# Normalised SSD and gated-linear-attention block with gated branches and output projection

A Trainium2 kernel in Tile, and a series of changes to it. Each change is traced through the code, then its result is given.

For each block of 512 tokens, generators queued by `begin` and advanced by `step` interleave projections on the PE with the SSD and GLA scans. Weights and activations are split into a high and a low F32R part, and `accum` forms each product from three matmuls in PSUM. A list `order` of (stage, pair, product), its entries from `NEARLY` on after `first.close()`, runs the gate, branch and output matrices, with the seven products of `PS` per pair spread over banks of `pj`, `pt` and `pc`. `out_stage` adds the residual, gathers row sums of squares in `ssf` tiles, scales the rows and stores them. Semaphores follow from recorded accesses; in the final loop `tc.manual_schedule` pins SP to the written order, and PE too for the last `2 * len(PS)` entries.

## The kernel

This version passes the check below. Parts that the changes do not touch are left out, as marked.

~~~python
from contextlib import ExitStack, nullcontext
import concourse.bass as bass
import concourse.tile as tile
from concourse import mybir
from concourse._compat import with_exitstack
F32 = mybir.dt.float32
F32R = mybir.dt.float32r
BF16 = mybir.dt.bfloat16
U8 = mybir.dt.uint8
AF = mybir.ActivationFunctionType
ALU = mybir.AluOpType
P = 128
D = 1024
KT = 8
META = 16
BLK = 512
NCH = BLK // P
SG = 4
GH = 4
NH = 16
EPS = 1e-6
NWR = 3
NSQ = 5
NT4 = 5
NACT = 8
NC1 = 8
NAS = 6
LATE_G = 2
LEVELS = (64, 32, 16, 8, 4, 2)
NMSK = len(LEVELS) + 1
QSCALE = 128.0 ** -0.5
ITEMP = 1.0 / 16.0
T_SSD = 0
T_GLA = 16
T_GATE = 32
@with_exitstack
def trunk_kernel(ctx: ExitStack, tc: tile.TileContext, xm, xmt, w_feat, w_tok, w_zm, w_br, w_o,
                 cf32, cmsk, pvec, fnw, hvec, gw2, out):
    nc = tc.nc
    seq = xm.shape[0] - META
    nblk = seq // BLK
    cnt = [0]
    def mk(pool, shape, dt, tag, **kw):
        cnt[0] += 1
        return pool.tile(shape, dt, tag=tag, name=f"{tag}_{cnt[0]}", **kw)
    base = ctx.enter_context(tc.tile_pool(name="base", bufs=1))
    wdram = ctx.enter_context(tc.tile_pool(name="wdram", bufs=1, space=bass.MemoryType.DRAM))
    dpool = ctx.enter_context(tc.tile_pool(name="dpool", bufs=2, space=bass.MemoryType.DRAM))
    mhalf = base.tile([P, 4], F32, name="mhalf")
    nc.vector.memset(mhalf, -0.5)
    def left(name):
        return wdram.tile([P, BLK], F32, tag=name, name=name, bufs=1)
    u_left = [[left(f"u_{b}_{kt}") for kt in range(KT)] for b in range(nblk)]
    y_left = [[[left(f"y{n}_{b}_{kt}") for kt in range(KT)] for b in range(nblk)] for n in range(2)]
    HB = BLK // 2
    UNIT = 2 * BLK
# ... lines 57 to 69 left out
    def new_sums(name):
        return [[wdram.tile([P, 2, BLK], F32, tag=f"{name}_t{i}_{j}", name=f"{name}_t{i}_{j}", bufs=1)
                 for j in range(4)] for i in range(2)]
    def braw_u(s):
        return lambda k, t: u_left[2 * s + t][k]
    def braw_y(n, s):
        return lambda k, t: y_left[n][2 * s + t][k]
    def braw_o(k, t):
        return w_o[t, :, k * BLK:(k + 1) * BLK]
# ... lines 79 to 91 left out
    ueven = ctx.enter_context(tc.tile_pool(name="ueven", bufs=KT))
    inputs = ctx.enter_context(ExitStack())
    spool = inputs.enter_context(tc.tile_pool(name="spool", bufs=2))
    uodd = inputs.enter_context(tc.tile_pool(name="uodd", bufs=KT))
    wpool = inputs.enter_context(tc.tile_pool(name="wpool", bufs=3))
    first = ctx.enter_context(ExitStack())
    def pool1(name, bufs):
        return first.enter_context(tc.tile_pool(name=name, bufs=bufs, side="right"))
    bpool, wk, sm, const = pool1("bpool", 1), pool1("wk", 2), pool1("sm", 4), pool1("const", 1)
    pj = ctx.enter_context(tc.tile_pool(name="pj", bufs=3, space=bass.MemoryType.PSUM))
    pt = ctx.enter_context(tc.tile_pool(name="pt", bufs=3, space=bass.MemoryType.PSUM))
    pc = ctx.enter_context(tc.tile_pool(name="pc", bufs=2, space=bass.MemoryType.PSUM))
    def bank(pool, tag):
        return mk(pool, [P, 512], F32, tag)
    cst = const.tile([P, 4, P], F32, name="cst")
# ... lines 107 to 109 left out
    pv = const.tile([P, 118], F32, name="pv")
# ... lines 111 to 114 left out
    gla_w = pv[:, 96:98]
    gate_b = pv[:, 98:102]
    d_skip = pv[:, 102:118]
    ones_r = const.tile([P, P], F32R, name="ones_r")
    ones = ones_r.bitcast(F32)
    ones_t = mk(wk, [P, P], F32, "bt")
    nc.vector.memset(ones_t, 1.0)
    nc.scalar.activation(ones_r, ones_t, AF.Copy)
    s_ssd = const.tile([P, SG, 256], F32, name="s_ssd")
    s_gla = const.tile([P, GH, 256], F32, name="s_gla")
    tails = const.tile([P, 16, 3], F32, name="tails")
    nc.vector.memset(tails, 0.0)
    kept, unsaved = {}, []
    def load_w(key, src):
        n = src.shape[-1]
        hl = mk(wpool, [P, 2, 512], F32R, "whl", bufs=4)[:, :, :n]
        if key in kept:
            nc.sync.dma_start(hl.bitcast(F32), kept[key])
        else:
            save(2)
            raw = raws.pop(key) if key in raws else load_raw(src)
            nc.scalar.activation(hl[:, 0], raw, AF.Copy)
            nc.gpsimd.tensor_tensor(hl[:, 1], raw, hl[:, 0].bitcast(F32), op=ALU.subtract)
            kept[key] = wdram.tile([P, 2, n], F32, tag="k_" + key, name="k_" + key, bufs=1)
            unsaved.append((kept[key], hl.bitcast(F32)))
        return hl[:, 0], hl[:, 1]
    raws = {}
    def load_raw(src):
        raw = mk(wpool, [P, 512], F32, "wr", bufs=NWR)[:, :src.shape[-1]]
        nc.sync.dma_start(raw, src)
        return raw
    def save(n):
        while len(unsaved) > n:
            nc.sync.dma_start(*unsaved.pop(0))
    def accum(ps, stat, mov, first, last, **kw):
        (sh, sl), (mh, ml) = stat, mov
        nc.tensor.matmul(ps, sh, mh, start=first, stop=False, **kw)
        nc.tensor.matmul(ps, sh, ml, start=False, stop=False, **kw)
        nc.tensor.matmul(ps, sl, mh, start=False, stop=last, **kw)
    def proj_feat(key, src, segs, moving):
        pss = [bank(pj, "pj") for _ in segs]
        for half in range(2):
            h, lo = load_w(f"{key}_{half}", src[:, half * 512:(half + 1) * 512])
            for k4 in range(4):
                kt = half * 4 + k4
                cs = slice(k4 * P, (k4 + 1) * P)
                for ps, (a, n) in zip(pss, segs):
                    accum(ps[:, :n], (h[:, cs], lo[:, cs]), moving(kt, a, n), kt == 0, kt == KT - 1)
        return pss
    def proj_tok(key, src, u, starts, banks, width=256, per=2, sub=None):
        nq = KT // per
        opened = set()
        for q0 in range(0, nq, 2):
            if q0 == nq // 2:
                yield
            ws = [load_w(f"{key}_{q}", src[:, q * per * width:(q + 1) * per * width]) for q in (q0, q0 + 1)]
            for n, ((bk, ps), a) in enumerate(zip(banks, starts)):
                c0 = sub if sub is not None and n >= NCH else 0
                for k2 in range(2 * per):
                    kt = q0 * per + k2
                    h, lo = ws[k2 // per]
                    cs = slice(k2 % per * width + c0, (k2 % per + 1) * width)
                    accum(ps[:, c0:width], tuple(u[kt][:, i, a:a + P] for i in range(2)),
                          (h[:, cs], lo[:, cs]), bk not in opened, kt == KT - 1, skip_group_check=True)
                    opened.add(bk)
    def halves_of(pool, tag):
        bks = [bank(pool, tag) for _ in range(2)]
        return bks, [(i // 2, bks[i // 2][:, i % 2 * 256:(i % 2 + 1) * 256]) for i in range(4)]
    def rstd_of(ssq, n, scale):
        r = mk(sm, [P, 4], F32, "rstd")
        nc.vector.tensor_scalar(r[:, :n], ssq, scale, EPS, op0=ALU.mult, op1=ALU.add)
        nc.gpsimd.tensor_tensor(r[:, :n], r[:, :n], mhalf[:, :n], op=ALU.pow)
        return r
    def split(h, lo, src):
        nc.scalar.activation(h, src, AF.Copy)
        nc.vector.tensor_tensor(lo, src, h.bitcast(F32), op=ALU.subtract)
    def u_tile(b):
        return mk(uodd, [P, 2, BLK], F32R, "uo") if b % 2 else mk(ueven, [P, 2, META + BLK], F32R, "ue")
    def load_u(b):
# ... lines 194 to 196 left out
        u = []
        def rows_load(r0, n, i=None):
            xt = mk(wk, [P, D], F32, "tok4", bufs=NT4) if i is None else mk(spool, [P, META + BLK], F32, "acc")[:, :BLK]
            nc.sync.dma_start(xt[:n], xm[r0:r0 + n, :] if i is None else xm[r0:r0 + n, i * BLK:(i + 1) * BLK])
            return xt
        def rstd_rows(ss, n):
            r = mk(sm, [P, 1], F32, "rs1")
            nc.vector.tensor_scalar(r[:n], ss[:n], 1.0 / D, EPS, op0=ALU.mult, op1=ALU.add)
            nc.gpsimd.tensor_tensor(r[:n], r[:n], mhalf[:n, 0:1], op=ALU.pow)
            return r
        def rows_rstd(r0, n, vector):
            ss = mk(sm, [P, 1], F32, "ss")
            xt = rows_load(r0, n)
            if vector:
                nc.vector.scalar_tensor_tensor(xt[:n], xt[:n], 1.0, xt[:n], op0=ALU.mult, op1=ALU.mult,
                                               accum_out=ss[:n])
            else:
                nc.scalar.activation(xt[:n], xt[:n], AF.Square, accum_out=ss[:n])
            return rstd_rows(ss, n)
# ... lines 216 to 265 left out
    def fetch_u(b):
        next_u[b] = yield from load_u(b)
# ... lines 268 to 270 left out
    hv = const.tile([P, 2, NH], F32, name="hv")
    nc.sync.dma_start(hv, hvec)
    hcw = const.tile([P, 16, 4], F32, name="hcw")
    nc.vector.tensor_scalar(hcw, conv_w, 0.5, None, op0=ALU.mult)
    hcb = const.tile([P, 16], F32, name="hcb")
    nc.vector.tensor_scalar(hcb, conv_b, 0.5, None, op0=ALU.mult)
    hsw = const.tile([P, 8], F32, name="hsw")
    nc.vector.tensor_scalar(hsw, ssd_w, 0.5, None, op0=ALU.mult)
    hgw = const.tile([P, 2], F32, name="hgw")
    nc.vector.tensor_scalar(hgw, gla_w, 0.5, None, op0=ALU.mult)
    nega = const.tile([P, NH], F32, name="nega")
    nc.scalar.activation(nega, hv[:, 1], AF.Exp)
    nc.vector.tensor_scalar(nega, nega, -1.0, None, op0=ALU.mult)
    w2 = const.tile([48, 512], F32R, name="w2")
    msk = const.tile([P, NMSK, P], U8, name="msk")
    def late_constants():
        w2r = mk(wk, [P, META + BLK], F32, "act", bufs=NACT)[:48, :512]
        for i in range(3):
            nc.sync.dma_start(w2r[16 * i:16 * i + 16, :], gw2)
        nc.scalar.activation(w2, w2r, AF.Copy)
        nc.vector.tensor_tensor(w2[32:48], w2r[32:48], w2[32:48].bitcast(F32), op=ALU.subtract)
        mstg = mk(wk, [P, D], F32, "tok4", bufs=NT4)[:, :NMSK * P]
        nc.sync.dma_start(mstg, cmsk)
        nc.vector.tensor_copy(msk.rearrange("p l t -> p (l t)"), mstg)
# ... lines 295 to 317 left out
        def t80(tag):
            return mk(sm, [P, 5, NH], F32, tag, bufs=1)[:, :nck]
# ... lines 320 to 360 left out
    def gates(o):
        m0, tt, chunks, g_all = o.m0, o.tt, o.chunks, o.g_all
        ast = mk(wk, [P, META + BLK], F32R, "act", bufs=NACT)[:48, :tt]
        for a, n in ([(0, META), (m0, BLK)] if m0 else [(0, BLK)]):
            ps = bank(pt, "pt")
            for i, (ca, cn) in enumerate(chunks):
                if a <= ca < a + n:
                    nc.tensor.transpose(ps[:48, ca - a:ca - a + cn], o.alr[:cn, i], ident[:cn, :cn])
            nc.scalar.activation(ast[:, a:a + n], ps[:48, :n], AF.Copy)
            nc.vector.tensor_tensor(ast[:32, a:a + n], ps[:32, :n], ast[:32, a:a + n].bitcast(F32),
                                    op=ALU.subtract)
            nc.scalar.activation(ast[:16, a:a + n], ps[:16, :n], AF.Copy)
        yield
        for h2 in range(0, GH, 2):
            gmt = mk(wk, [P, 2, META + BLK], F32, "tok4", bufs=NT4)
            for h in (h2, h2 + 1):
                gm = gmt[:, h % 2, :tt]
                gb = gate_b[:, h:h + 1]
                for i, (a, n) in enumerate(o.segs_all):
                    ps = bank(*((pt, "pt") if i else (pj, "pj")))
                    nc.tensor.matmul(ps[:, :n], w2[:, h * P:(h + 1) * P], ast[:, a:a + n],
                                     start=True, stop=True)
                    nc.vector.tensor_scalar(gm[:, a:a + n], ps[:, :n], gb, 0.0, op0=ALU.add, op1=ALU.min)
                    nc.scalar.activation(g_all[:, h, a:a + n], ps[:, :n], AF.Abs, bias=gb)
            ga = g_all[:, h2:h2 + 2, :tt]
            nc.scalar.activation(ga, ga, AF.Exp, scale=-1.0)
            nc.scalar.activation(ga, ga, AF.Ln, bias=1.0)
            yield
            for h in (h2, h2 + 1):
                nc.vector.tensor_tensor(gmt[:, h % 2, :tt], gmt[:, h % 2, :tt], g_all[:, h, :tt], op=ALU.subtract)
                for a, n in chunks:
                    nc.vector.tensor_tensor_scan(g_all[:, h, a:a + n], ones[:, :n], gmt[:, h % 2, a:a + n], 0.0,
                                                 op0=ALU.mult, op1=ALU.add)
                yield
    def ssd_proj(o, g):
        m0, tt = o.m0, o.tt
        feats = []
        zs = mk(wk, [P, NCH, 256], F32, "tok4", bufs=NT4)
        if g == 0:
            pss = [bank(*pl) for pl in [(pj, "pj")] * 3 + [(pt, "pt")] + ([(pc, "pc")] if m0 else [])]
            yield from proj_tok("zm", w_zm, o.u, o.starts + [0] * o.ci0, list(enumerate(pss)), 288, 1, 256)
            begin(dt_chain(o, pss[NCH:] + pss[:NCH]))
            done = [(ps[:, :256], zs[:, c]) for c, ps in enumerate(pss[:NCH])]
        else:
            pss, places = halves_of(pj, "pj")
            yield from proj_tok(f"z{g}", w_tok[g], o.u, o.starts, places)
            done = [(ps, zs[:, 2 * r:2 * r + 2].rearrange("p c f -> p (c f)")) for r, ps in enumerate(pss)]
        for ps, dst in done:
            evicted[:] = [nc.scalar.activation(dst, ps, AF.Tanh, scale=0.5)]
            nc.vector.scalar_tensor_tensor(dst, dst, 1.0, ps, op0=ALU.add, op1=ALU.mult)
        yield
        for j in range(4):
            ti = g * 4 + j
            pss = proj_feat(f"s{ti}", w_feat[T_SSD + ti], o.segs_all, o.mov)
            cin = mk(spool, [P, 3 + META + BLK], F32, "cin")
            acc = mk(spool, [P, META + BLK], F32, "acc")[:, :tt]
            nc.scalar.activation(cin[:, 0:3], tails[:, ti, :], AF.Copy)
            for ps, (a, n) in zip(pss, o.segs_all):
                nc.scalar.activation(cin[:, 3 + a:3 + a + n], ps[:, :n], AF.Copy)
                evicted[:] = [nc.scalar.activation(acc[:, a:a + n], ps[:, :n], AF.Identity, scale=hcw[:, ti, 3:4],
                                                   bias=hcb[:, ti:ti + 1])]
            nc.gpsimd.tensor_copy(tails[:, ti, :], cin[:, tt:tt + 3])
            for k in range(3):
                nc.vector.scalar_tensor_tensor(acc, cin[:, k:k + tt], hcw[:, ti, k:k + 1], acc,
                                               op0=ALU.mult, op1=ALU.add)
            f = mk(wk, [P, META + BLK], F32, "act", bufs=NACT)
            nc.scalar.activation(f[:, :tt], acc, AF.Tanh)
            nc.vector.scalar_tensor_tensor(f[:, :tt], f[:, :tt], 1.0, acc, op0=ALU.add, op1=ALU.mult)
            feats.append(f)
            yield
        begin(ssd_scan(o, g, feats, zs))
    cbs, evicted = {}, []
    def behind():
        return tc.issue_after(evicted[-1].ins) if evicted else nullcontext()
    def fetch_cb(o, g, c):
        cbs[g, c] = cb = mk(spool, [P, 4, P], F32, "cb", bufs=3)
        nc.sync.dma_start(cb, o.cumd[4 * g:4 * g + 4, c * P:(c + 1) * P].unsqueeze(0).to_broadcast([P, 4, P]))
    def ssd_scan(o, g, feats, zs):
        m0, ci0 = o.m0, o.ci0
        tkd, tkc, wde, ecu, dec = o.tkd, o.tkc, o.wde, o.ecu, o.dec
        x0, x1, bf, cf = feats
        fetch_cb(o, g, 0)
        yield
        hs = slice(4 * g, 4 * g + 4)
        def hb(t, n):
            return t.unsqueeze(2).to_broadcast([n, 4, 64])
        if m0:
            ps = bank(pt, "pt")
            for j, f in enumerate((x0, x1, bf)):
                nc.tensor.transpose(ps[:META, j * P:(j + 1) * P], f[:, :META], ident)
            xw = mk(wk, [P, 4, 64], F32, "c1", bufs=NC1)
            nc.vector.tensor_tensor(xw[:META], ps[:META, :256].rearrange("p (a c) -> p a c", c=64),
                                    hb(wde[:META, 0, hs], META), op=ALU.mult)
            btm = mk(wk, [P, P], F32, "bt")
            nc.scalar.activation(btm[:META], ps[:META, 256:384], AF.Copy)
        def meta_state():
            ps = bank(pc, "pc")
            nc.tensor.matmul(ps[:, :256], btm[:META], xw[:META].rearrange("p a c -> p (a c)"),
                             start=True, stop=True)
            nc.vector.tensor_copy(s_ssd[:, g], ps[:, :256])
# ... lines 461 to 465 left out
        nc.vector.tensor_tensor(scm, sc.rearrange("p (c t) -> p c t", t=P),
                                tri.unsqueeze(1).to_broadcast([P, NCH, P]), op=ALU.mult)
        yt = mk(wk, [P, NCH, 256], F32, "tok4", bufs=NT4)
        ssq = mk(sm, [P, 4], F32, "ssq")
        held = {}
        def before(c):
            a = m0 + c * P
            ci = ci0 + c
            if c + 1 < NCH:
                fetch_cb(o, g, c + 1)
            cb = cbs.pop((g, c))
            ps = bank(pt, "pt")
            for j, f in enumerate((x0, x1, bf)):
                nc.tensor.transpose(ps[:, j * P:(j + 1) * P], f[:, a:a + P], ident)
            px = ps[:, :256].rearrange("p (h c) -> p h c", c=64)
            xdt = mk(wk, [P, 4, 64], F32, "c1", bufs=NC1)
            nc.vector.tensor_tensor(xdt, px, hb(tkd[:, ci, hs], P), op=ALU.mult)
            xw = mk(wk, [P, 4, 64], F32, "c1", bufs=NC1)
            nc.vector.tensor_tensor(xw, px, hb(wde[:, ci, hs], P), op=ALU.mult)
            nc.vector.tensor_tensor(yt[:, c].rearrange("p (h c) -> p h c", c=64), px,
                                    hb(d_skip[:, hs], P), op=ALU.mult)
            bt = mk(wk, [P, P], F32, "bt")
            nc.scalar.activation(bt, ps[:, 256:384], AF.Copy)
            dm = mk(wk, [P, 4, P], F32, "sq", bufs=NSQ)
            with behind() if o.b == 0 else nullcontext():
                for h in range(4):
                    nc.scalar.activation(dm[:, h], cb[:, h], AF.Relu, scale=-1.0,
                                         bias=tkc[:, ci, 4 * g + h:4 * g + h + 1])
                nc.scalar.activation(dm, dm, AF.Exp, scale=-1.0)
            nc.vector.tensor_tensor(dm, dm, scm[:, c].unsqueeze(1).to_broadcast([P, 4, P]), op=ALU.mult)
            held[c] = xdt, xw, bt, dm
        def after(c):
            a = m0 + c * P
            ci = ci0 + c
            xdt, xw, bt, dm = held.pop(c)
            py = bank(pc, "pc")
            for h in range(4):
                nc.tensor.matmul(py[:, h * 64:(h + 1) * 64], dm[:, h], xdt[:, h], start=True, stop=True)
            nc.tensor.matmul(py[:, 256:512], cf[:, a:a + P], s_ssd[:, g], start=True, stop=True)
            pst = bank(pc, "pc")
            nc.tensor.matmul(pst[:, :256], bt, xw.rearrange("p a c -> p (a c)"), start=True, stop=True)
            sv = s_ssd[:, g].rearrange("p (h c) -> p h c", c=64)
            nc.gpsimd.tensor_tensor(sv, sv, hb(dec[:, ci, hs], P), op=ALU.mult)
            nc.vector.tensor_tensor(s_ssd[:, g], s_ssd[:, g], pst[:, :256], op=ALU.add)
            yo = mk(wk, [P, 4, 64], F32, "c1", bufs=NC1)
            nc.vector.tensor_tensor(yo, py[:, 256:512].rearrange("p (h c) -> p h c", c=64),
                                    hb(ecu[:, ci, hs], P), op=ALU.mult)
            yof = yo.rearrange("p a c -> p (a c)")
            nc.vector.tensor_tensor(yof, yof, py[:, 0:256], op=ALU.add)
            nc.vector.tensor_tensor(yof, yof, yt[:, c], op=ALU.add)
            nc.vector.tensor_tensor(yt[:, c], yof, zs[:, c], op=ALU.mult)
            jk = mk(wk, [P, 256], BF16, "junk", bufs=1)
            nc.scalar.activation(jk, yt[:, c], AF.Square, accum_out=ssq[:, c:c + 1])
        before(0)
        yield
# ... lines 521 to 528 left out
        yield
        r = rstd_of(ssq, 4, 1.0 / 1024)
        for c in range(NCH):
            nc.scalar.activation(yt[:, c], yt[:, c], AF.Identity, scale=r[:, c:c + 1])
        yield
        for j in range(2):
            ps = bank(pt, "pt")
            for c in range(NCH):
                nc.tensor.transpose(ps[:, c * P:(c + 1) * P], yt[:, c, j * P:(j + 1) * P], ident)
            yo = mk(wk, [P, BLK], F32, "gg", bufs=4)
            nc.scalar.activation(yo, ps, AF.Identity, scale=hsw[:, 2 * g + j:2 * g + j + 1])
            nc.scalar.dma_start(y_left[0][o.b][2 * g + j], yo)
    def gla_proj(o, h):
        m0 = o.m0
        t0 = T_GLA + 4 * h
        qs = mk(wk, [P, META + BLK], F32, "act", bufs=NACT)
        ps, = proj_feat(f"g{t0}", w_feat[t0], o.segs_real, o.mov)
        evicted[:] = [nc.scalar.activation(qs[:, :BLK], ps, AF.Copy, scale=QSCALE)]
        yield
        kf = mk(wk, [P, META + BLK], F32, "act", bufs=NACT)
        for ps, (a, n) in zip(proj_feat(f"g{t0 + 1}", w_feat[t0 + 1], o.segs_all, o.mov), o.segs_all):
            evicted[:] = [nc.scalar.activation(kf[:, a:a + n], ps[:, :n], AF.Copy)]
        yield
        vh = mk(wk, [P, NCH, 256], F32R, "tok4", bufs=NT4)
        vl = mk(wk, [P, NCH, 256], F32R, "tok4", bufs=NT4)
        vm = None
        pss, places = halves_of(pj, "pj")
        if m0:
            vm = mk(wk, [P, 256], F32, "c1", bufs=NC1)[:META]
            pv5 = bank(pt, "pt")
            places.append((2, pv5[:, :256]))
        yield from proj_tok(f"v{h}", w_tok[SG + h], o.u, o.starts + [0] * o.ci0, places)
        last, gs = o.b == nblk - 1 and h >= LATE_G, []
        if last:
            begin(gla_scan(o, h, qs, kf, (vh, vl), vm, gs, h == GH - 1))
        if m0:
            nc.scalar.activation(vm, pv5[:META, :256], AF.Copy)
        for r, ps in enumerate(pss):
            split(*[t[:, 2 * r:2 * r + 2].rearrange("p c f -> p (c f)") for t in (vh, vl)], ps)
        yield
        if last and h < GH - 1:
            late_g.append(gla_gates(o, h, gs))
            return
        for gen in late_g:
            yield from gen
        late_g.clear()
        yield from gla_gates(o, h, gs)
        if not last:
            begin(gla_scan(o, h, qs, kf, (vh, vl), vm, gs))
    late_g = []
    def gla_gates(o, h, gs):
        t0 = T_GLA + 4 * h
        for j in range(2):
            ps, = proj_feat(f"g{t0 + 2 + j}", w_feat[t0 + 2 + j], o.segs_real, o.mov)
            gg = mk(wk, [P, BLK], F32, "gg", bufs=4)
            nc.scalar.activation(gg, ps, AF.Tanh, scale=0.5)
            nc.vector.scalar_tensor_tensor(gg, gg, 1.0, ps, op0=ALU.add, op1=ALU.mult)
            gs.append(gg)
            yield
    def gla_scan(o, h, qs, kf, vt, vm, gs, last=False):
        m0, tt = o.m0, o.tt
        gf = o.g_all[:, h, :tt]
# ... lines 591 to 614 left out
            def view(t):
                return t.rearrange("p (b two h) -> p b two h", two=2, h=half)
            def view5(t):
                return t.rearrange("p (r o b two h) -> p r o b two h", o=2, b=npc, two=2, h=half)
# ... lines 619 to 651 left out
        def turn_keys():
            ps = bank(pt, "pt")
            for c in range(NCH):
                nc.tensor.transpose(ps[:, c * P:(c + 1) * P], kd[:, m0 + c * P:m0 + (c + 1) * P], ident)
            kdt.extend(mk(wk, [P, NCH, P], F32R, "kdt", bufs=2) for _ in range(2))
            split(*[t.rearrange("p c t -> p (c t)") for t in kdt], ps)
# ... lines 658 to 675 left out
        def halves(t):
            return t.rearrange("p (r o b two) -> p r o b two", o=2, b=P // 2, two=2)
# ... lines 678 to 758 left out
    def begin(gen):
        begun.append(gen)
    def step():
        running.extend(begun)
        begun.clear()
        for gen in list(running):
            if next(gen, running) is running:
                running.remove(gen)
    def beside_unit(key):
        for j in range(4):
            for c in range(2):
                yield from make_sums(wpool, "wr", NWR, *sums[key], j, c, nc.scalar)
                yield
# ... lines 772 to 801 left out
    def pool2(name, bufs, **kw):
        return ctx.enter_context(tc.tile_pool(name=name, bufs=bufs, reuse_waits="tile", **kw))
# ... lines 804 to 809 left out
    m_left = [[wdram.tile([P, 4, BLK], F32, tag=f"m_{b}_{j}", name=f"m_{b}_{j}", bufs=1) for j in range(2)]
              for b in range(nblk)]
    class Stage:
        def __init__(self, name, key, npairs, araw, fetch, use):
            self.name, self.npairs, self.araw, self.fetch, self.use = name, npairs, araw, fetch, use
            self.braw, self.sums = sums[key]
            self.b, self.braws, self.a, self.araws, self.ps, self.snap = {}, {}, {}, {}, {}, {}
        def load_b(self, p, j):
            src = {1: lambda j: self.braw(j, 0), 2: lambda j: self.braw(4 + j, 0), 3: lambda j: self.braw(4 + j, 1),
                   4: lambda j: self.sums[1][j][:, 1], 5: lambda j: self.sums[0][j][:, 1],
                   6: lambda j: self.sums[1][j][:, 0], 7: lambda j: self.sums[0][j][:, 0]}[p]
            pool, tag, nb = bt_raws.get("all") or bt_raws["early"]
            raw = self.braws[p, j] = mk(pool, [P, BLK], F32, tag, bufs=nb)
            nc.sync.dma_start(raw, src(j))
        def prep_b(self, p, j):
            raw = self.braws[p, j]
            t = u_tile(0)[:, :, :BLK] if p < 3 else mk(bpl[p], [P, 2, BLK], F32R, f"b{p}")
            nc.scalar.activation(t[:, 0], raw, AF.Copy)
            nc.vector.tensor_tensor(t[:, 1], raw, t[:, 0].bitcast(F32), op=ALU.subtract)
            self.b[p, j] = t
        def load_a(self, n):
            def raw(i, j):
                t = mk(rpl, [P, 4, P], F32, "ar", bufs=8)
                nc.sync.dma_start(t, self.araw(n, i, j))
                return t
            self.araws[n] = [raw(0, 0), raw(1, 0), raw(1, 1), raw(0, 1)]
            self.a[n] = {1: self.araws[n][0], 2: self.araws[n][3]}
        def sum_a(self, n):
            a11, a21, a22, a12 = self.araws.pop(n)
            s1, s2, s4 = [mk(rpl, [P, 4, P], F32, "as", bufs=NAS) for _ in range(3)]
            nc.gpsimd.tensor_tensor(s1, a21, a22, op=ALU.add)
            nc.gpsimd.tensor_tensor(s2, s1, a11, op=ALU.subtract)
            nc.gpsimd.tensor_tensor(a21, a11, a21, op=ALU.subtract)
            nc.gpsimd.tensor_tensor(s4, a12, s2, op=ALU.subtract)
            self.a[n].update({3: s4, 4: a22, 5: s1, 6: s2, 7: a21})
        def prep_a(self, n, p):
            src = self.a[n][p]
            t = mk(apl, [P, 2, 4, P], F32R, "a")
            nc.scalar.activation(t[:, 0], src, AF.Copy)
            latest[:] = [nc.vector.tensor_tensor(t[:, 1], src, t[:, 0].bitcast(F32), op=ALU.subtract)]
            self.a[n][p] = t
        def product(self, n, p, early=False):
            key, pool, tag = {1: ("a", pj, "pj"), 6: ("a",) * 3, 5: ("a",) * 3, 3: ("a",) * 3, 2: ("c", pc, "pc"),
                              7: ("b", pt, "pt"), 4: ("b",) * 3}[p]
            if p in (1, 2, 7):
                self.ps[n, key] = bank(pool, tag)
            ps = self.ps[n, key]
            a = self.a[n][p]
            if (self, n, p) == order[-1]:
                for c in (slice(0, HB), slice(HB, BLK)):
                    for j in range(4):
                        bt = self.b[p, j]
                        accum(ps[:, c], (a[:, 0, j], a[:, 1, j]), (bt[:, 0, c], bt[:, 1, c]), False, j == 3,
                              skip_group_check=True)
                    self.use(n, *DONE[p], ps, None, c)
                return
            for j in range(4):
                bt = self.b[p, j]
                accum(ps, (a[:, 0, j], a[:, 1, j]), (bt[:, 0], bt[:, 1]), p in (1, 2, 7) and j == 0, j == 3,
                      skip_group_check=True)
            if p in (1, 6, 5):
                if early and p == 6:
                    return
                self.snapshot(n, p, early)
            if p in DONE:
                key, sn = {2: ("c", 1), 5: ("b", 5), 4: ("b", 6), 3: ("a", None)}[p]
                self.use(n, *DONE[p], self.ps[n, key], self.snap.get((n, sn)))
        def snapshot(self, n, p, early=False):
            sn = (mk(rpl, [P, 4, P], F32, "as", bufs=NAS).rearrange("p k c -> p (k c)") if early
                  else mk(opl, [P, BLK], F32, "sn", bufs=6))
            nc.scalar.activation(sn, self.ps[n, "a"], AF.Copy)
            self.snap[n, p] = sn
    latest, later, order = [], [], []
    DONE = {2: (0, 0), 5: (1, 1), 4: (1, 0), 3: (0, 1)}
    stores = []
    def store(dst, src):
        stores.append((dst, src))
    def io():
        return mk(opl, [P, BLK], F32, "io", bufs=8)
    def total(ps, snap):
        if snap is None:
            return ps
        nc.vector.tensor_tensor(snap, snap, ps, op=ALU.add)
        return snap
    def gate_stage(s):
        def use(n, i, t, ps, snap):
            x = total(ps, snap)
            th = io() if snap is None else snap
            nc.scalar.activation(th, x, AF.Tanh, scale=0.5)
            store(g_left[2 * s + t][2 * n + i], th)
        return Stage(f"gate{s}", ("g", s), 8,
                     lambda n, i, j: w_feat[T_GATE + 2 * n + i, :, j * BLK:(j + 1) * BLK].rearrange(
                         "p (k c) -> p k c", c=P), lambda n, i, t: None, use)
    def branch_stage(s, nb):
        got = {}
        def fetch(n, i, t):
            d, b = 2 * n + i, 2 * s + t
            th = io()
            nc.sync.dma_start(th, g_left[b][nb * 8 + d])
            part = None
            if nb:
                part = io()
                nc.sync.dma_start(part, p_left[b][d])
            got[n, i, t] = th, part
        def use(n, i, t, ps, snap):
            d, b = 2 * n + i, 2 * s + t
            th, part = got.pop((n, i, t))
            x = total(ps, snap)
            nc.vector.scalar_tensor_tensor(th, th, 1.0, x, op0=ALU.add, op1=ALU.mult)
            if nb == 0:
                store(p_left[b][d], th)
            else:
                nc.vector.tensor_tensor(part, part, th, op=ALU.add)
                store(m_left[b][d // 4][:, d % 4], part)
# ... lines 924 to 926 left out
    def out_stage():
        fns, res, ssq, at_once = [], {}, {}, []
        def fetch(n, i, t):
            r0 = (2 * n + i) * P
            r = res[n, i, t] = io()
            nc.sync.dma_start(r, xm[META + r0:META + r0 + P, t * BLK:(t + 1) * BLK])
            if t and len(fns) < 2:
                for hf in range(2):
                    fns.append(mk(opl, [P, BLK], F32, "br", bufs=5))
                    nc.sync.dma_start(fns[hf], fnw[:, hf * BLK:(hf + 1) * BLK].to_broadcast([P, BLK]))
        def use(n, i, t, ps, snap, cols=None):
            r = res[n, i, t]
            if snap is not None and n >= seq // (2 * P) - 2:
                nc.vector.scalar_tensor_tensor(r, snap, 0.5, r, op0=ALU.mult, op1=ALU.add)
            else:
                ps = total(ps, snap)
            first = (n, i) not in ssq
            if first:
                ssq[n, i] = mk(spl, [P, 3], F32, "ssf", bufs=8)
            q = ssq[n, i]
            jk = mk(spl, [P, BLK], BF16, "junk", bufs=1)
            c = cols or slice(0, BLK)
            k = t + (c.start > 0)
            latest[:] = [nc.vector.scalar_tensor_tensor(r[:, c], ps[:, c], 0.5, r[:, c], op0=ALU.mult, op1=ALU.add)]
            nc.scalar.activation(jk[:, c], r[:, c], AF.Square, accum_out=q[:, k:k + 1])
            row = n, i, t
            if row == at_once[-1] or (first and (n, i) in [w[:2] for w in at_once[1:]]):
                if k < 2:
                    nc.vector.tensor_tensor(r[:, c], r[:, c], fns[t][:, c], op=ALU.mult)
                if k == 1 and not first:
                    mean(q)
                if k == 2:
                    last = nc.vector.scalar_tensor_tensor(q[:, 0:1], q[:, 2:3], 1.0 / D, q[:, 0:1],
                                                          op0=ALU.mult, op1=ALU.add)
                    nc.gpsimd.tensor_tensor(q[:, 0:1], q[:, 0:1], mhalf[:, 0:1], op=ALU.pow)
                    with tc.issue_after(last.ins):
                        nc.vector.tensor_tensor(r[:, c], r[:, c], fns[t][:, c], op=ALU.mult)
                    finish(*row)
            elif row in at_once:
                scale(*row)
                finish(*row)
        def mean(q):
            nc.vector.tensor_tensor(q[:, 0:1], q[:, 0:1], q[:, 1:2], op=ALU.add)
            nc.vector.tensor_scalar(q[:, 0:1], q[:, 0:1], 1.0 / D, EPS, op0=ALU.mult, op1=ALU.add)
        def scale(n, i, t):
            q = ssq[n, i]
            mean(q)
            nc.gpsimd.tensor_tensor(q[:, 0:1], q[:, 0:1], mhalf[:, 0:1], op=ALU.pow)
        def finish(n, i, t):
            r0 = (2 * n + i) * P
            q = ssq[n, i][:, 0:1]
            early, late = res[n, i, 1 - t], res[n, i, t]
            if (n, i, t) in at_once[1:]:
                nc.scalar.activation(early, early, AF.Identity, scale=q)
                if (n, i, t) == at_once[-1]:
                    nc.vector.tensor_scalar(late, late, q, None, op0=ALU.mult)
                else:
                    nc.vector.scalar_tensor_tensor(late, late, q, fns[t], op0=ALU.mult, op1=ALU.mult)
# ... lines 985 to 987 left out
            for hf, o in ((1 - t, early), (t, late)):
                store(out[r0:r0 + P, hf * BLK:(hf + 1) * BLK], o)
        def behind(fn, *row):
            with tc.issue_after(latest[0].ins):
                fn(*row)
        for i, (n, p) in enumerate(out_order):
            row = n, *DONE.get(p, (0, 0))
            if p in (3, 4) and i + 4 < len(out_order):
                later.append((i + 1, lambda row=row: behind(scale, *row)))
                later.append((i + 3, lambda row=row: behind(finish, *row)))
            elif p in (3, 4):
# ... lines 999 to 1002 left out
    PS = (1, 2, 6, 7, 5, 3, 4)
    def pairs_of(npairs, last=False):
        return [(n + i, p) for n in range(0, npairs, 2)
                for p in (PS[:5] + (4, 3) if last and n == npairs - 2 else PS) for i in range(2)]
# ... lines 1007 to 1015 left out
    NEARLY = 6
    AHEAD, LOAD = 5, 9
    todo = {}
    def at(pos, fn):
        pos = max(pos, -1)
        todo.setdefault(int(pos // 1), []).append((pos, fn))
    def load_sum_a(st, n):
        st.load_a(n)
        st.sum_a(n)
# ... lines 1025 to 1040 left out
    for key, st in zip(late, (stages[0], stages[-4])):
        i, end = begins[stages.index(st)] + 9, begins[stages.index(st) + 1] - 16
        for j in range(4):
            for c in range(2):
                def begin_sums(key=key, j=j, c=c, pos=i + (end - i) * (2 * j + c) / 8):
                    def gen():
                        yield from make_sums(opl, "io", 8, *sums[key], j, c, nc.scalar)
                    g = gen()
                    for k in range(3):
                        at(pos + 2 * k, lambda: next(g, None))
                begin_sums()
    def run(i):
        for _, fn in sorted(todo.get(i, []), key=lambda e: e[0]):
            fn()
    def flush(due):
        for dst, src in due:
            nc.scalar.dma_start(dst, src)
    st = stages[0]
    st.b.update(early_b)
    def b_ops(j):
        st.load_b(6, j)
        st.prep_b(6, j)
    def early(n, p):
        st.product(n, p, True)
        flush(stores)
        stores.clear()
    between = {
        0: [lambda: st.load_a(0), lambda: st.load_a(1), lambda: st.load_b(6, 0)],
# ... lines 1069 to 1079 left out
    while running or begun or k in between:
        for fn in between.get(k, []):
            fn()
        if running or begun:
            step()
        k += 1
    ordered.close()
    first.close()
    bpl.update({p: pool2(f"bops{p}", 4, side="right") for p in (7, 5, 3, 4)})
    opl, spl = pool2("outs", 1, side="right"), pool2("small", 4, side="right")
    bt_raws["all"] = opl, "br", 5
    for n in range(2):
        st.snapshot(n, 6)
    run_out = ExitStack()
    run_out.enter_context(tc.manual_schedule(engines={mybir.EngineType.SP}))
    run(-1)
    for i, (st, n, p) in enumerate(order):
        if i == len(order) - 2 * len(PS):
            run_out.close()
            run_out.enter_context(tc.manual_schedule(engines={mybir.EngineType.PE, mybir.EngineType.SP}))
        if i >= NEARLY:
            due, stores[:] = stores[:], []
            st.product(n, p)
            flush(due)
        run(i)
    for dst, src in stores:
        nc.sync.dma_start(dst, src)
    run_out.close()
def _layout(inputs):
    import numpy as np
    x = np.asarray(inputs["x"])[0]
    xm = np.concatenate([np.asarray(inputs["meta_tokens"]), x], axis=0)
    w_in = np.asarray(inputs["w_in"])[0]
    f = w_in.dtype
    def tiles(w, width):
        n = w.shape[1] // width
        t = w.reshape(KT, P, n, width).transpose(2, 1, 0, 3)
        return np.ascontiguousarray(t.reshape(n, P, KT * width))
    o_z, o_xs, o_b, o_c, o_dt = 0, 1024, 2048, 2560, 3072
    o_q, o_k, o_v, o_g, o_a, o_m = 3088, 3600, 4112, 5136, 6160, 6176
    def cols(o, n):
        return w_in[:, o:o + n]
    feat = []
    for g in range(SG):
        feat += [cols(o_xs + g * 256, 256), cols(o_b + g * P, P), cols(o_c + g * P, P)]
    for h in range(GH):
        feat += [cols(o_q + h * P, P), cols(o_k + h * P, P), cols(o_g + h * 256, 256)]
    feat += [cols(o_m, 2048)]
    w_zm = tiles(np.concatenate([cols(o_z, 256), cols(o_dt, 16), cols(o_a, 16)], axis=1), 288)[0]
    w_feat = tiles(np.concatenate(feat, axis=1), P)
    w_tok = tiles(np.concatenate([cols(o_z, 1024), cols(o_v, 1024)], axis=1), 256)
    wb = np.asarray(inputs["w_branch"])[0]
    w_br = np.concatenate([tiles(wb[0], P), tiles(wb[1], P)], axis=0)
    w_o = tiles(np.asarray(inputs["w_out"])[0], 512)
    idx = np.arange(P)
    cf32 = np.zeros((P, 4, P), f)
    cf32[:, 0] = np.eye(P)
    cf32[:, 1] = idx[None, :] >= idx[:, None]
    row, col = idx[:, None], idx[None, :]
    cf32[:, 2] = col > row
    cf32[:, 3] = col < row
    cmsk = np.zeros((P, NMSK, P), f)
    cmsk[:, 0] = np.eye(P)
    for i, h in enumerate(LEVELS + (1,)):
        if i:
            cmsk[:, i] = (row // (2 * h) == col // (2 * h)) & (row // h != col // h)
    def pcol(v):
        return v.reshape(-1, P).T
    cw = np.asarray(inputs["conv_w"])[0]
    cb = np.asarray(inputs["conv_b"])[0]
    order = []
    for g in range(SG):
        order += [2 * g, 2 * g + 1, 8 + g, 12 + g]
    cw_t = cw.reshape(4, 16, P)[:, order].transpose(2, 1, 0).reshape(P, 64)
    cb_t = cb.reshape(16, P)[order].T
    d_skip = np.broadcast_to(np.asarray(inputs["d_skip"])[0][None], (P, NH))
    pvec = np.concatenate([pcol(np.asarray(inputs["norm_w"])[0]), cw_t, cb_t,
                           pcol(np.asarray(inputs["ssd_norm_w"])[0]), pcol(np.asarray(inputs["gla_norm_w"])[0]),
                           pcol(np.asarray(inputs["gla_gate_b"])[0]), d_skip], axis=1)
    hvec = np.stack([np.asarray(inputs["dt_bias"])[0], np.asarray(inputs["a_log"])[0]])
    hvec = np.broadcast_to(hvec[None], (P, 2, NH))
    xmt = np.ascontiguousarray(xm.T.reshape(KT, P, -1).transpose(1, 0, 2))
    return {"xm": xm, "xmt": xmt, "w_feat": w_feat, "w_tok": w_tok, "w_zm": w_zm, "w_br": w_br, "w_o": w_o, "cf32": cf32, "cmsk": cmsk.reshape(P, -1),
            "pvec": pvec, "fnw": np.asarray(inputs["final_norm_w"])[None], "hvec": hvec,
            "gw2": np.asarray(inputs["gla_gate_w2"])[0]}
def kernel(**inputs):
# ... lines 1166 to 1170 left out
    for name, a in _layout(inputs).items():
        a = _np.ascontiguousarray(a)
        arrays[f"in_{name}"] = a
        args.append(nc.dram_tensor(f"in_{name}", a.shape, mybir.dt.from_np(a.dtype), kind="ExternalInput").ap())
    shape = inputs["x"].shape
    args.append(nc.dram_tensor("out_h", shape[1:], F32, kind="ExternalOutput").ap())
# ... lines 1177 to 1181 left out
~~~

## The check

Each version is built for the chip and then run in the instruction-level simulator with its race detector on. The run must end, and the outputs must be finite and agree with the reference within bounds. A version can fail by a data race (a PSUM bank conflict among them), a semaphore race, a deadlock, NaN or inf, wrong values, a read of memory that it has not written, or a refusal by the build. The simulator fills memory that was never written with NaN and refuses most reads of bytes that still belong to an earlier tile. Tile gives a tile its slot at its first write; tiles of one tag take their slots in the order in which the code first writes them, while other ready work may be reordered; a deadlock over slots is found when the kernel is built.

## Change 1, to the kernel above

~~~diff
--- before.py
+++ after.py
@@ -1,4 +1,4 @@
-from contextlib import ExitStack, nullcontext
+from contextlib import ExitStack
 import concourse.bass as bass
 import concourse.tile as tile
 from concourse import mybir
@@ -406,7 +406,7 @@
             yield from proj_tok(f"z{g}", w_tok[g], o.u, o.starts, places)
             done = [(ps, zs[:, 2 * r:2 * r + 2].rearrange("p c f -> p (c f)")) for r, ps in enumerate(pss)]
         for ps, dst in done:
-            evicted[:] = [nc.scalar.activation(dst, ps, AF.Tanh, scale=0.5)]
+            nc.scalar.activation(dst, ps, AF.Tanh, scale=0.5)
             nc.vector.scalar_tensor_tensor(dst, dst, 1.0, ps, op0=ALU.add, op1=ALU.mult)
         yield
         for j in range(4):
@@ -417,8 +417,8 @@
             nc.scalar.activation(cin[:, 0:3], tails[:, ti, :], AF.Copy)
             for ps, (a, n) in zip(pss, o.segs_all):
                 nc.scalar.activation(cin[:, 3 + a:3 + a + n], ps[:, :n], AF.Copy)
-                evicted[:] = [nc.scalar.activation(acc[:, a:a + n], ps[:, :n], AF.Identity, scale=hcw[:, ti, 3:4],
-                                                   bias=hcb[:, ti:ti + 1])]
+                nc.scalar.activation(acc[:, a:a + n], ps[:, :n], AF.Identity, scale=hcw[:, ti, 3:4],
+                                     bias=hcb[:, ti:ti + 1])
             nc.gpsimd.tensor_copy(tails[:, ti, :], cin[:, tt:tt + 3])
             for k in range(3):
                 nc.vector.scalar_tensor_tensor(acc, cin[:, k:k + tt], hcw[:, ti, k:k + 1], acc,
@@ -429,12 +429,10 @@
             feats.append(f)
             yield
         begin(ssd_scan(o, g, feats, zs))
-    cbs, evicted = {}, []
-    def behind():
-        return tc.issue_after(evicted[-1].ins) if evicted else nullcontext()
+    cbs = {}
     def fetch_cb(o, g, c):
         cbs[g, c] = cb = mk(spool, [P, 4, P], F32, "cb", bufs=3)
-        nc.sync.dma_start(cb, o.cumd[4 * g:4 * g + 4, c * P:(c + 1) * P].unsqueeze(0).to_broadcast([P, 4, P]))
+        nc.scalar.dma_start(cb, o.cumd[4 * g:4 * g + 4, c * P:(c + 1) * P].unsqueeze(0).to_broadcast([P, 4, P]))
     def ssd_scan(o, g, feats, zs):
         m0, ci0 = o.m0, o.ci0
         tkd, tkc, wde, ecu, dec = o.tkd, o.tkc, o.wde, o.ecu, o.dec
@@ -487,11 +485,10 @@
             bt = mk(wk, [P, P], F32, "bt")
             nc.scalar.activation(bt, ps[:, 256:384], AF.Copy)
             dm = mk(wk, [P, 4, P], F32, "sq", bufs=NSQ)
-            with behind() if o.b == 0 else nullcontext():
-                for h in range(4):
-                    nc.scalar.activation(dm[:, h], cb[:, h], AF.Relu, scale=-1.0,
-                                         bias=tkc[:, ci, 4 * g + h:4 * g + h + 1])
-                nc.scalar.activation(dm, dm, AF.Exp, scale=-1.0)
+            for h in range(4):
+                nc.scalar.activation(dm[:, h], cb[:, h], AF.Relu, scale=-1.0,
+                                     bias=tkc[:, ci, 4 * g + h:4 * g + h + 1])
+            nc.scalar.activation(dm, dm, AF.Exp, scale=-1.0)
             nc.vector.tensor_tensor(dm, dm, scm[:, c].unsqueeze(1).to_broadcast([P, 4, P]), op=ALU.mult)
             held[c] = xdt, xw, bt, dm
         def after(c):
@@ -543,11 +540,11 @@
         t0 = T_GLA + 4 * h
         qs = mk(wk, [P, META + BLK], F32, "act", bufs=NACT)
         ps, = proj_feat(f"g{t0}", w_feat[t0], o.segs_real, o.mov)
-        evicted[:] = [nc.scalar.activation(qs[:, :BLK], ps, AF.Copy, scale=QSCALE)]
+        nc.scalar.activation(qs[:, :BLK], ps, AF.Copy, scale=QSCALE)
         yield
         kf = mk(wk, [P, META + BLK], F32, "act", bufs=NACT)
         for ps, (a, n) in zip(proj_feat(f"g{t0 + 1}", w_feat[t0 + 1], o.segs_all, o.mov), o.segs_all):
-            evicted[:] = [nc.scalar.activation(kf[:, a:a + n], ps[:, :n], AF.Copy)]
+            nc.scalar.activation(kf[:, a:a + n], ps[:, :n], AF.Copy)
         yield
         vh = mk(wk, [P, NCH, 256], F32R, "tok4", bufs=NT4)
         vl = mk(wk, [P, NCH, 256], F32R, "tok4", bufs=NT4)
@@ -936,10 +933,8 @@
                     nc.sync.dma_start(fns[hf], fnw[:, hf * BLK:(hf + 1) * BLK].to_broadcast([P, BLK]))
         def use(n, i, t, ps, snap, cols=None):
             r = res[n, i, t]
-            if snap is not None and n >= seq // (2 * P) - 2:
+            if snap is not None:
                 nc.vector.scalar_tensor_tensor(r, snap, 0.5, r, op0=ALU.mult, op1=ALU.add)
-            else:
-                ps = total(ps, snap)
             first = (n, i) not in ssq
             if first:
                 ssq[n, i] = mk(spl, [P, 3], F32, "ssf", bufs=8)
@@ -953,7 +948,7 @@
             if row == at_once[-1] or (first and (n, i) in [w[:2] for w in at_once[1:]]):
                 if k < 2:
                     nc.vector.tensor_tensor(r[:, c], r[:, c], fns[t][:, c], op=ALU.mult)
-                if k == 1 and not first:
+                if k == 1:
                     mean(q)
                 if k == 2:
                     last = nc.vector.scalar_tensor_tensor(q[:, 0:1], q[:, 2:3], 1.0 / D, q[:, 0:1],
@@ -1090,21 +1085,16 @@
     bt_raws["all"] = opl, "br", 5
     for n in range(2):
         st.snapshot(n, 6)
-    run_out = ExitStack()
-    run_out.enter_context(tc.manual_schedule(engines={mybir.EngineType.SP}))
-    run(-1)
-    for i, (st, n, p) in enumerate(order):
-        if i == len(order) - 2 * len(PS):
-            run_out.close()
-            run_out.enter_context(tc.manual_schedule(engines={mybir.EngineType.PE, mybir.EngineType.SP}))
-        if i >= NEARLY:
-            due, stores[:] = stores[:], []
-            st.product(n, p)
-            flush(due)
-        run(i)
-    for dst, src in stores:
-        nc.sync.dma_start(dst, src)
-    run_out.close()
+    with tc.manual_schedule(engines={mybir.EngineType.PE, mybir.EngineType.SP}):
+        run(-1)
+        for i, (st, n, p) in enumerate(order):
+            if i >= NEARLY:
+                due, stores[:] = stores[:], []
+                st.product(n, p)
+                flush(due)
+            run(i)
+        for dst, src in stores:
+            nc.sync.dma_start(dst, src)
 def _layout(inputs):
     import numpy as np
     x = np.asarray(inputs["x"])[0]
~~~

The change removes the `evicted` ordering, issues `fetch_cb` from `nc.scalar`, adds `snap` to `r` directly for every row, drops `not first` before `mean(q)`, and orders PE and SP manually throughout the final loop. Two things are to be checked: whether `q[:, 0:1]` and `q[:, 1:2]` are both written whenever `mean(q)` runs, and whether the manual PE order over `order` lets every slot be released.

Each column of `q` gets its data from the Square with `accum_out=q[:, k:k + 1]`, where `k = t + (c.start > 0)`. Row tile (n, 1) is fed by p = 5, with (1, 1) in `DONE`, and only later by p = 4, with (1, 0). Its first `use` therefore has t = 1, k = 1 and `first` true. The arm `elif p in (3, 4):` is left the last four entries, and `at_once[1:]` covers (N, 1) for the last pair N, so this first call enters the branch.

Under `if k == 1:` it runs `mean(q)`, which reads `q[:, 0:1]` of a fresh `ssf` tile that holds only column 1. Those bytes still belong to an earlier row's tile, and the read is refused. A chip would not be harmed: the Square of p = 4 writes column 0 anew before `scale` calls `mean`.

The PE order closes no circle ahead of this. `product` takes `self.a` and `self.b` entries whose preparation is already written, and the readers of a reused bank are written earlier too.

Verdict: it reads memory that it has not written, or goes out of bounds.

Result: the version read memory that it had not written, or went out of bounds.

~~~text
RuntimeError: Attempt to read data for sbuf tensor ssf_4434_24551 (id: 3551) accessed memory that's potentially conflicting with
  - ssf_4328_23907 (line 45, id: 3457)
~~~

## Change 2, to the kernel above

~~~diff
--- before.py
+++ after.py
@@ -1,4 +1,4 @@
-from contextlib import ExitStack, nullcontext
+from contextlib import ExitStack
 import concourse.bass as bass
 import concourse.tile as tile
 from concourse import mybir
@@ -406,7 +406,7 @@
             yield from proj_tok(f"z{g}", w_tok[g], o.u, o.starts, places)
             done = [(ps, zs[:, 2 * r:2 * r + 2].rearrange("p c f -> p (c f)")) for r, ps in enumerate(pss)]
         for ps, dst in done:
-            evicted[:] = [nc.scalar.activation(dst, ps, AF.Tanh, scale=0.5)]
+            nc.scalar.activation(dst, ps, AF.Tanh, scale=0.5)
             nc.vector.scalar_tensor_tensor(dst, dst, 1.0, ps, op0=ALU.add, op1=ALU.mult)
         yield
         for j in range(4):
@@ -417,8 +417,8 @@
             nc.scalar.activation(cin[:, 0:3], tails[:, ti, :], AF.Copy)
             for ps, (a, n) in zip(pss, o.segs_all):
                 nc.scalar.activation(cin[:, 3 + a:3 + a + n], ps[:, :n], AF.Copy)
-                evicted[:] = [nc.scalar.activation(acc[:, a:a + n], ps[:, :n], AF.Identity, scale=hcw[:, ti, 3:4],
-                                                   bias=hcb[:, ti:ti + 1])]
+                nc.scalar.activation(acc[:, a:a + n], ps[:, :n], AF.Identity, scale=hcw[:, ti, 3:4],
+                                     bias=hcb[:, ti:ti + 1])
             nc.gpsimd.tensor_copy(tails[:, ti, :], cin[:, tt:tt + 3])
             for k in range(3):
                 nc.vector.scalar_tensor_tensor(acc, cin[:, k:k + tt], hcw[:, ti, k:k + 1], acc,
@@ -429,12 +429,10 @@
             feats.append(f)
             yield
         begin(ssd_scan(o, g, feats, zs))
-    cbs, evicted = {}, []
-    def behind():
-        return tc.issue_after(evicted[-1].ins) if evicted else nullcontext()
+    cbs = {}
     def fetch_cb(o, g, c):
         cbs[g, c] = cb = mk(spool, [P, 4, P], F32, "cb", bufs=3)
-        nc.sync.dma_start(cb, o.cumd[4 * g:4 * g + 4, c * P:(c + 1) * P].unsqueeze(0).to_broadcast([P, 4, P]))
+        nc.scalar.dma_start(cb, o.cumd[4 * g:4 * g + 4, c * P:(c + 1) * P].unsqueeze(0).to_broadcast([P, 4, P]))
     def ssd_scan(o, g, feats, zs):
         m0, ci0 = o.m0, o.ci0
         tkd, tkc, wde, ecu, dec = o.tkd, o.tkc, o.wde, o.ecu, o.dec
@@ -487,11 +485,10 @@
             bt = mk(wk, [P, P], F32, "bt")
             nc.scalar.activation(bt, ps[:, 256:384], AF.Copy)
             dm = mk(wk, [P, 4, P], F32, "sq", bufs=NSQ)
-            with behind() if o.b == 0 else nullcontext():
-                for h in range(4):
-                    nc.scalar.activation(dm[:, h], cb[:, h], AF.Relu, scale=-1.0,
-                                         bias=tkc[:, ci, 4 * g + h:4 * g + h + 1])
-                nc.scalar.activation(dm, dm, AF.Exp, scale=-1.0)
+            for h in range(4):
+                nc.scalar.activation(dm[:, h], cb[:, h], AF.Relu, scale=-1.0,
+                                     bias=tkc[:, ci, 4 * g + h:4 * g + h + 1])
+            nc.scalar.activation(dm, dm, AF.Exp, scale=-1.0)
             nc.vector.tensor_tensor(dm, dm, scm[:, c].unsqueeze(1).to_broadcast([P, 4, P]), op=ALU.mult)
             held[c] = xdt, xw, bt, dm
         def after(c):
@@ -543,11 +540,11 @@
         t0 = T_GLA + 4 * h
         qs = mk(wk, [P, META + BLK], F32, "act", bufs=NACT)
         ps, = proj_feat(f"g{t0}", w_feat[t0], o.segs_real, o.mov)
-        evicted[:] = [nc.scalar.activation(qs[:, :BLK], ps, AF.Copy, scale=QSCALE)]
+        nc.scalar.activation(qs[:, :BLK], ps, AF.Copy, scale=QSCALE)
         yield
         kf = mk(wk, [P, META + BLK], F32, "act", bufs=NACT)
         for ps, (a, n) in zip(proj_feat(f"g{t0 + 1}", w_feat[t0 + 1], o.segs_all, o.mov), o.segs_all):
-            evicted[:] = [nc.scalar.activation(kf[:, a:a + n], ps[:, :n], AF.Copy)]
+            nc.scalar.activation(kf[:, a:a + n], ps[:, :n], AF.Copy)
         yield
         vh = mk(wk, [P, NCH, 256], F32R, "tok4", bufs=NT4)
         vl = mk(wk, [P, NCH, 256], F32R, "tok4", bufs=NT4)
@@ -936,13 +933,11 @@
                     nc.sync.dma_start(fns[hf], fnw[:, hf * BLK:(hf + 1) * BLK].to_broadcast([P, BLK]))
         def use(n, i, t, ps, snap, cols=None):
             r = res[n, i, t]
-            if snap is not None and n >= seq // (2 * P) - 2:
+            if snap is not None:
                 nc.vector.scalar_tensor_tensor(r, snap, 0.5, r, op0=ALU.mult, op1=ALU.add)
-            else:
-                ps = total(ps, snap)
             first = (n, i) not in ssq
             if first:
-                ssq[n, i] = mk(spl, [P, 3], F32, "ssf", bufs=8)
+                ssq[n, i] = mk(spl, [P, 3], F32, "ssf")
             q = ssq[n, i]
             jk = mk(spl, [P, BLK], BF16, "junk", bufs=1)
             c = cols or slice(0, BLK)
@@ -1090,21 +1085,16 @@
     bt_raws["all"] = opl, "br", 5
     for n in range(2):
         st.snapshot(n, 6)
-    run_out = ExitStack()
-    run_out.enter_context(tc.manual_schedule(engines={mybir.EngineType.SP}))
-    run(-1)
-    for i, (st, n, p) in enumerate(order):
-        if i == len(order) - 2 * len(PS):
-            run_out.close()
-            run_out.enter_context(tc.manual_schedule(engines={mybir.EngineType.PE, mybir.EngineType.SP}))
-        if i >= NEARLY:
-            due, stores[:] = stores[:], []
-            st.product(n, p)
-            flush(due)
-        run(i)
-    for dst, src in stores:
-        nc.sync.dma_start(dst, src)
-    run_out.close()
+    with tc.manual_schedule(engines={mybir.EngineType.PE, mybir.EngineType.SP}):
+        run(-1)
+        for i, (st, n, p) in enumerate(order):
+            if i >= NEARLY:
+                due, stores[:] = stores[:], []
+                st.product(n, p)
+                flush(due)
+            run(i)
+        for dst, src in stores:
+            nc.sync.dma_start(dst, src)
 def _layout(inputs):
     import numpy as np
     x = np.asarray(inputs["x"])[0]
~~~

The change removes the `evicted` ordering, moves `fetch_cb` to `nc.scalar`, adds `snap` to `r` for every row, gives `ssf` its pool's default slots, and orders PE and SP manually throughout the final loop. Two things are to be checked: whether four `ssf` slots cover all rows live between `use` and `finish`, and whether the manual PE order never waits on work placed behind it.

`spl` is `pool2("small", 4, side="right")`, so `ssf` has four slots, and two pairs make four tiles over 14 entries. First writes fall at entries 2 and 3 (p = 2) and 8 and 9 (p = 5). `finish` is queued at `i + 3`: p = 3 at 10 and 11 gives 13 and 14, p = 4 at 12 and 13 gives 15 and 16. The next group first writes at 16, 17, 22 and 23, against releases at 13, 14, 15 and 16, so four slots cover the live rows.

`product` reads `self.a[n][p]` and `self.b[p, j]` as split tiles, and their preparation is written before it. Of three `pj` banks, two open at entries 0 and 1, are last read at 10 and 11, and reopen at 14 and 15. `pt` opens at 6 and 7, is last read at 12 and 13, and reopens at 20 and 21; a `pc` bank is read within its own p = 2 call. Every PE wait points to earlier-written work.

`r` takes half of `snap`, then half of `ps`, once each. With three `cb` slots, a `cb` load on the ACT queue waits for writes of `o.cumd` and for Relus that are written ahead of it.

Verdict: it passes the check.

Result: the version passed the check.

## Change 3, on top of change 2

~~~diff
--- before.py
+++ after.py
@@ -1,4 +1,4 @@
-from contextlib import ExitStack
+from contextlib import ExitStack, nullcontext
 import concourse.bass as bass
 import concourse.tile as tile
 from concourse import mybir
@@ -429,10 +429,12 @@
             feats.append(f)
             yield
         begin(ssd_scan(o, g, feats, zs))
-    cbs = {}
+    cbs, evicted = {}, []
+    def behind():
+        return tc.issue_after(evicted[-1].ins) if evicted else nullcontext()
     def fetch_cb(o, g, c):
         cbs[g, c] = cb = mk(spool, [P, 4, P], F32, "cb", bufs=3)
-        nc.scalar.dma_start(cb, o.cumd[4 * g:4 * g + 4, c * P:(c + 1) * P].unsqueeze(0).to_broadcast([P, 4, P]))
+        nc.sync.dma_start(cb, o.cumd[4 * g:4 * g + 4, c * P:(c + 1) * P].unsqueeze(0).to_broadcast([P, 4, P]))
     def ssd_scan(o, g, feats, zs):
         m0, ci0 = o.m0, o.ci0
         tkd, tkc, wde, ecu, dec = o.tkd, o.tkc, o.wde, o.ecu, o.dec
@@ -544,7 +546,7 @@
         yield
         kf = mk(wk, [P, META + BLK], F32, "act", bufs=NACT)
         for ps, (a, n) in zip(proj_feat(f"g{t0 + 1}", w_feat[t0 + 1], o.segs_all, o.mov), o.segs_all):
-            nc.scalar.activation(kf[:, a:a + n], ps[:, :n], AF.Copy)
+            evicted[:] = [nc.scalar.activation(kf[:, a:a + n], ps[:, :n], AF.Copy)]
         yield
         vh = mk(wk, [P, NCH, 256], F32R, "tok4", bufs=NT4)
         vl = mk(wk, [P, NCH, 256], F32R, "tok4", bufs=NT4)
@@ -937,7 +939,7 @@
                 nc.vector.scalar_tensor_tensor(r, snap, 0.5, r, op0=ALU.mult, op1=ALU.add)
             first = (n, i) not in ssq
             if first:
-                ssq[n, i] = mk(spl, [P, 3], F32, "ssf")
+                ssq[n, i] = mk(spl, [P, 3], F32, "ssf", bufs=8)
             q = ssq[n, i]
             jk = mk(spl, [P, BLK], BF16, "junk", bufs=1)
             c = cols or slice(0, BLK)
~~~

The change issues the `fetch_cb` DMA from `nc.sync`, defines `behind` and records the `kf` eviction in `evicted`, and gives `ssf` eight slots. Two things are to be checked: whether the `cb` loads on the SP queue wait for `o.cumd` and for free `cb` slots without a circular wait, and whether eight `ssf` slots fit in `spl` beside the other pools.

`ssd_scan` opens with `fetch_cb(o, g, 0)`, and the plain function `before(c)` fetches chunk c + 1, pops chunk c and writes the four Relus that read it. One scan holds two `cb` tiles inside `before` and one between steps, so even two scans need 2 + 1 of the three slots. The Trainium skill's DMA page puts semaphore waits on the issuing sequencer, so a blocked load holds up the SP loads behind it. The call sites do not move: the load waits for writes of `o.cumd` and for Relus written ahead of it. Weight loads on `nc.sync` likewise wait for splits and matmuls of earlier tiles. All these waits point back in the written order, so no circle forms.

An `ssf` tile is 12 bytes per partition, padded to 32, so eight slots take 256 bytes, 128 more than four. The line becomes the one the kernel prints, beside the same `opl` and `bops` pools. `behind` is defined but called by no `dm` activation here, so recording `kf` orders nothing.

Verdict: it passes the check.

Result: the version passed the check.

## Change 4, on top of change 3

~~~diff
--- before.py
+++ after.py
@@ -406,7 +406,7 @@
             yield from proj_tok(f"z{g}", w_tok[g], o.u, o.starts, places)
             done = [(ps, zs[:, 2 * r:2 * r + 2].rearrange("p c f -> p (c f)")) for r, ps in enumerate(pss)]
         for ps, dst in done:
-            nc.scalar.activation(dst, ps, AF.Tanh, scale=0.5)
+            evicted[:] = [nc.scalar.activation(dst, ps, AF.Tanh, scale=0.5)]
             nc.vector.scalar_tensor_tensor(dst, dst, 1.0, ps, op0=ALU.add, op1=ALU.mult)
         yield
         for j in range(4):
@@ -417,8 +417,8 @@
             nc.scalar.activation(cin[:, 0:3], tails[:, ti, :], AF.Copy)
             for ps, (a, n) in zip(pss, o.segs_all):
                 nc.scalar.activation(cin[:, 3 + a:3 + a + n], ps[:, :n], AF.Copy)
-                nc.scalar.activation(acc[:, a:a + n], ps[:, :n], AF.Identity, scale=hcw[:, ti, 3:4],
-                                     bias=hcb[:, ti:ti + 1])
+                evicted[:] = [nc.scalar.activation(acc[:, a:a + n], ps[:, :n], AF.Identity, scale=hcw[:, ti, 3:4],
+                                                   bias=hcb[:, ti:ti + 1])]
             nc.gpsimd.tensor_copy(tails[:, ti, :], cin[:, tt:tt + 3])
             for k in range(3):
                 nc.vector.scalar_tensor_tensor(acc, cin[:, k:k + tt], hcw[:, ti, k:k + 1], acc,
@@ -487,10 +487,11 @@
             bt = mk(wk, [P, P], F32, "bt")
             nc.scalar.activation(bt, ps[:, 256:384], AF.Copy)
             dm = mk(wk, [P, 4, P], F32, "sq", bufs=NSQ)
-            for h in range(4):
-                nc.scalar.activation(dm[:, h], cb[:, h], AF.Relu, scale=-1.0,
-                                     bias=tkc[:, ci, 4 * g + h:4 * g + h + 1])
-            nc.scalar.activation(dm, dm, AF.Exp, scale=-1.0)
+            with behind() if o.b == 0 else nullcontext():
+                for h in range(4):
+                    nc.scalar.activation(dm[:, h], cb[:, h], AF.Relu, scale=-1.0,
+                                         bias=tkc[:, ci, 4 * g + h:4 * g + h + 1])
+                nc.scalar.activation(dm, dm, AF.Exp, scale=-1.0)
             nc.vector.tensor_tensor(dm, dm, scm[:, c].unsqueeze(1).to_broadcast([P, 4, P]), op=ALU.mult)
             held[c] = xdt, xw, bt, dm
         def after(c):
@@ -542,7 +543,7 @@
         t0 = T_GLA + 4 * h
         qs = mk(wk, [P, META + BLK], F32, "act", bufs=NACT)
         ps, = proj_feat(f"g{t0}", w_feat[t0], o.segs_real, o.mov)
-        nc.scalar.activation(qs[:, :BLK], ps, AF.Copy, scale=QSCALE)
+        evicted[:] = [nc.scalar.activation(qs[:, :BLK], ps, AF.Copy, scale=QSCALE)]
         yield
         kf = mk(wk, [P, META + BLK], F32, "act", bufs=NACT)
         for ps, (a, n) in zip(proj_feat(f"g{t0 + 1}", w_feat[t0 + 1], o.segs_all, o.mov), o.segs_all):
@@ -935,8 +936,10 @@
                     nc.sync.dma_start(fns[hf], fnw[:, hf * BLK:(hf + 1) * BLK].to_broadcast([P, BLK]))
         def use(n, i, t, ps, snap, cols=None):
             r = res[n, i, t]
-            if snap is not None:
+            if snap is not None and n >= seq // (2 * P) - 2:
                 nc.vector.scalar_tensor_tensor(r, snap, 0.5, r, op0=ALU.mult, op1=ALU.add)
+            else:
+                ps = total(ps, snap)
             first = (n, i) not in ssq
             if first:
                 ssq[n, i] = mk(spl, [P, 3], F32, "ssf", bufs=8)
~~~

The change records more evictions in `evicted`, places the `dm` activations of block 0 behind the latest one, and routes `snap` through `total` for all but the last pairs. Two things are to be checked: whether the instruction in `evicted[-1]` never depends on the `dm` activations held behind it, and whether `r` receives half of `ps` and half of `snap` exactly once on each branch.

`evicted` holds one ACT instruction, replaced at each recorded eviction, and `behind()` reads it when `before(c)` is traced. The instruction therefore exists before the four Relus and the Exp that the block holds back. It reads a projection bank and writes `dst`, `acc`, `qs` or `kf`. Its waits are for matmuls of that projection and for slots of `tok4`, `acc` or `act`, and the lines that record or use `evicted` are now those of the kernel printed above, which passes. The held `dm` is created later, so the eviction reads nothing that comes from it, and the new edge runs from earlier to later code. An empty list, or a block other than 0, gives `nullcontext()`.

For `n >= seq // (2 * P) - 2` with a snapshot, the vector engine adds half of `snap` to `r`, and the later line with `ps[:, c], 0.5` adds half of `ps`. Otherwise `total` returns `ps` alone when `snap` is None, or adds `ps` into `snap` and returns that sum, and the same later line adds half of it. Snapshots 1, 5 and 6 go to p = 2, 5 and 4, one use each, so the in-place sum reaches no second reader.

Verdict: it passes the check.

Result: the version passed the check.

## Change 5, on top of change 2

~~~diff
--- before.py
+++ after.py
@@ -948,7 +948,7 @@
             if row == at_once[-1] or (first and (n, i) in [w[:2] for w in at_once[1:]]):
                 if k < 2:
                     nc.vector.tensor_tensor(r[:, c], r[:, c], fns[t][:, c], op=ALU.mult)
-                if k == 1 and not first:
+                if k == 1:
                     mean(q)
                 if k == 2:
                     last = nc.vector.scalar_tensor_tensor(q[:, 0:1], q[:, 2:3], 1.0 / D, q[:, 0:1],
~~~

The change drops the `not first` condition, so that `use` in `out_stage` calls `mean(q)` whenever `k == 1` in that branch. Two things are to be checked: whether `q[:, 0:1]` has been written whenever `mean(q)` reads it, and whether each row's `q[:, 0:1]` combines both halves and applies `1.0 / D` and `EPS` exactly once before the `pow`.

The sums reach `q` through the Square with `accum_out=q[:, k:k + 1]`, and `k` equals t for a whole row. `PS` places p = 5 before p = 4, and `DONE` maps them to (1, 1) and (1, 0), so tile (n, 1) meets `use` first with t = 1. The last four entries of `out_order` fall to `elif p in (3, 4):`, and `at_once[1:]` covers (N, 1) of the last pair N. That first call, with `first` true and k = 1, enters the branch and now runs `mean(q)`. Its first line reads `q[:, 0:1]`, which this `ssf` tile has not written. With four slots and four tiles per two pairs, the bytes belong to an earlier row, and the simulator refuses the read.

The row's final value is not where it breaks. The p = 4 Square replaces `q[:, 0:1]`, `q[:, 1:2]` is untouched by `mean`, and `scale` then combines both halves with `1.0 / D` and `EPS` once before the `pow`. A chip would discard the early value unharmed; the simulator stops at the read.

Verdict: it reads memory that it has not written, or goes out of bounds.

Result: the version read memory that it had not written, or went out of bounds.

~~~text
RuntimeError: Attempt to read data for sbuf tensor ssf_4434_24551 (id: 3551) accessed memory that's potentially conflicting with
  - ssf_4388_24243 (line 45, id: 3511)
~~~

## Change 6, to the kernel above

~~~diff
--- before.py
+++ after.py
@@ -936,13 +936,11 @@
                     nc.sync.dma_start(fns[hf], fnw[:, hf * BLK:(hf + 1) * BLK].to_broadcast([P, BLK]))
         def use(n, i, t, ps, snap, cols=None):
             r = res[n, i, t]
-            if snap is not None and n >= seq // (2 * P) - 2:
+            if snap is not None:
                 nc.vector.scalar_tensor_tensor(r, snap, 0.5, r, op0=ALU.mult, op1=ALU.add)
-            else:
-                ps = total(ps, snap)
             first = (n, i) not in ssq
             if first:
-                ssq[n, i] = mk(spl, [P, 3], F32, "ssf", bufs=8)
+                ssq[n, i] = mk(spl, [P, 3], F32, "ssf")
             q = ssq[n, i]
             jk = mk(spl, [P, BLK], BF16, "junk", bufs=1)
             c = cols or slice(0, BLK)
~~~

The change makes `use` in `out_stage` add half of `snap` to `r` for every row that has one, removing the `total` path, and gives `ssf` the default slot count of `spl`. Two things are to be checked: whether four `ssf` slots cover every row live until its `finish` under this schedule, and whether `r` receives half of `ps` and half of `snap` exactly once.

`spl` has four slots by default, and the first write of an `ssf` tile is an ACT Square. In a group of 14 entries, tiles start at 2, 3, 8 and 9. `later.append((i + 3, …))` places `finish` at 13 and 14 for p = 3 and at 15 and 16 for p = 4. The next group starts its tiles at 16, 17, 22 and 23, so each slot's last reader is written before its next owner. PE is free before the last 14 entries and may run ahead, but tiles of one tag are first written in code order. A Square that waits for a slot waits on a `finish` whose own products and sums are all written earlier, so no circle forms.

For `snap is not None` the first line makes `r` equal to half of `snap` plus `r`, and the line that sets `latest[:]` adds half of `ps[:, c]`. Without a snapshot only the second acts. The final product calls `use` with None and two disjoint column halves, so each column gets its half of `ps` once, and `first` still guards `mean(q)`.

Verdict: it passes the check.

Result: the version passed the check.
